# A change to a kernel

A Trainium2 kernel in raw Bass. Each change is traced through the code before it is run; then its result is given, and at the end why.

## The inputs

From the reference program:

~~~python
D_MODEL = 1024
BATCH = 1
SEQ = 512
DEPTH = 1
CHUNK = 64
N_LEFT_CHUNKS = 8
BAND = (N_LEFT_CHUNKS + 1) * CHUNK
A_HEADS = 8
A_HEAD_DIM = 64
A_WIDTH = A_HEADS * A_HEAD_DIM
REL_CLIP = 256
B_HEADS = 8
B_HEAD_DIM = 64
B_WIDTH = B_HEADS * B_HEAD_DIM
IDX_HEADS = 8
IDX_DIM = 32
TOPK_MAX = 256
Q_BLOCK = 128
ROPE_THETA = 500000.0
ROT_DIM_B = B_HEAD_DIM // 4
ROT_DIM_IDX = IDX_DIM // 4
EPS = 1e-6
NEG = -1e30
SPLIT_SIZES = (
    A_WIDTH, A_WIDTH, A_WIDTH, A_WIDTH,
    B_WIDTH, B_HEAD_DIM, B_HEAD_DIM, B_WIDTH,
    IDX_HEADS * IDX_DIM, IDX_DIM, IDX_HEADS,
    D_MODEL, D_MODEL,
)
IN_WIDTH = sum(SPLIT_SIZES)
DEPTH_2 = 2
N_MIXERS = 2
N_A_LAYERS = (DEPTH_2 + 1) // 2
N_B_LAYERS = DEPTH_2 // 2
HG_HEADS = 6
HG_KDIM = 128
HG_VDIM = 128
HG_CHUNK = 64
HG_F = HG_HEADS * HG_KDIM
HG_V = HG_HEADS * HG_VDIM
MLA_HEADS = 6
MLA_Q_LORA = 384
MLA_KV_LORA = 256
MLA_NOPE = 128
MLA_ROPE = 64
MLA_QK = MLA_NOPE + MLA_ROPE
MLA_VDIM = 128
ROPE_THETA_2 = 10000.0
MIX_W = 768
def setup_inputs(seed=0):
    out = dict(first_inputs(seed))
    for name, value in second_inputs(seed + 1).items():
        if name != "x":
            out[name + "_2"] = value
    return out
def setup_inputs(seed=0):
    import zlib
    import numpy as np
    out = dict(_drawn_inputs(seed))
    spreads = {}
    factors = {'norm_gain': 3.452,
     'b_merge': 8.0,
     'rel_bias': 5.569,
     'mix_norm_g_2': 3.402,
     'ffn_norm_g_2': 2.84,
     'mem_norm_g_2': 8.0,
     'mem_q_norm_g_2': 8.0,
     'mem_k_norm_g_2': 8.0,
     'conv_b_2': 2.913,
     'hg_lb_logits_2': 2.902,
     'hg_out_norm_g_2': 4.622,
     'mla_qa_norm_g_2': 8.0,
     'mla_kva_norm_g_2': 8.0,
     'mla_q_norm_g_2': 8.0,
     'mla_k_norm_g_2': 8.0}
    for name, (base, spread) in spreads.items():
        noise = np.random.default_rng([zlib.crc32(name.encode()), seed]).standard_normal(out[name].shape)
        drawn = base * np.exp(spread * noise) if base else spread * noise
        out[name] = __import__('jax').numpy.asarray(drawn.astype(out[name].dtype))
    for name, factor in factors.items():
        out[name] = (out[name] * factor).astype(out[name].dtype)
    return out
~~~

## The kernel

This version passes the check below. Parts that the changes do not touch are left out, as marked.

~~~python
import itertools
from contextlib import ExitStack
import numpy as np
import concourse.bass as bass
from concourse import mybir
F32 = mybir.dt.float32
F32R = mybir.dt.float32r
I32 = mybir.dt.int32
I8 = mybir.dt.int8
ALU = mybir.AluOpType
ACT = mybir.ActivationFunctionType
P = 128
TOK = 512
# ... lines 14 to 22 left out
DH = 64
NHEAD = 8
IDXH = 8
IDXD = 32
# ... lines 27 to 31 left out
RING = 4
# ... lines 33 to 46 left out
        self.slabs, self.banks, self.kts, self.empties = slabs, banks, kts, empties
        self.done = slabs[-1] + 1
    def bank(self, t=0):
        return PLACE[self.banks[t]]
def plan_stream():
    jobs, emptied, place, before, n, u, at_ = {}, [], [], [], 0, 0, 0
    count = {"act": 0, "dve": 0}
    latest = {}
    def add(name, nslab, nbank, kts, who, among=(0, 1, 2, 3)):
# ... lines 56 to 58 left out
        for _ in range(nbank):
# ... lines 60 to 62 left out
            at_ = at_ % len(among) + 1
# ... lines 64 to 77 left out
    at_ = 0
    for k in range(KD):
        add(f"za{k}", 1, 1, KD, "act", (2, 4))
    at_ = 0
# ... lines 82 to 99 left out
    at_ = 0
# ... lines 101 to 104 left out
    at_ = 0
# ... lines 106 to 128 left out
    at_ = 0
    add("uv0", 1, NT, 2, "act", (3, 2, 0, 1))
    at_ = 0
    add("uv1", 1, NT, 2, "act", (0, 1, 4, 3))
    at_ = 0
    ffn(1)
    return jobs, emptied, place, before, n
JOBS, EMPTIED, PLACE, BEFORE, NSLAB = plan_stream()
# ... lines 137 to 157 left out
HEADS, GROUPS = plan_heads()
# ... lines 159 to 177 left out
def build(nc, stream, xt_in, memt_in, pars, convp, consts, rope_tabs, toep, masks8, resets, cz_in, pos_in, out):
    with ExitStack() as ctx:
        BASE = 16512
        KB = 1024
        def at(name, shape, kb, dt=F32):
            return nc.alloc_sbuf_tensor_at(name, shape, dt, offset=BASE + int(kb * KB))
        def bank(name):
            return ctx.enter_context(nc.psum_tensor(name, [P, TOK], F32))
        def sem(name):
            return ctx.enter_context(nc.semaphore(name))
# ... lines 188 to 193 left out
        CONST = at("CONST", [P, 7, P], 80)
        IDENT, ONES, BONES, ROTB, ROTI, ROTM, CHB = (CONST[:, i, :] for i in range(7))
# ... lines 196 to 204 left out
        TMP = at("TMP", [P, 2, TOK], 110)
        ST = at("ST", [P, 32], 114)
        NR = at("NR", [P, NT, 1], 114.25)
        HR = at("HR", [P, 2, 24, 1], 114.375)
        KS = at("KS", [P, 1, NT], 114.625)
        MX8 = at("MX8", [P, 8], 114.75)
        A0 = 115
        QA = at("QA", [P, 4, TOK], A0 + 0)
# ... lines 213 to 218 left out
        IQ = at("IQ", [P, 2, TOK], A0 + 48)
        IK = at("IK", [P, TOK], A0 + 52)
        COSI = at("COSI", [P, TOK], A0 + 54)
        SINI = at("SINI", [P, TOK], A0 + 56)
        KBT = at("KBT", [P, TOK], A0 + 58)
        COSB = at("COSB", [P, TOK], A0 + 60)
        SINB = at("SINB", [P, TOK], A0 + 62)
        PT2 = at("PT2", [P, 2, TOK], A0 + 60)
        VB = at("VB", [P, NT, DH], A0 + 64)
# ... lines 228 to 233 stand in the diff
        KAS = at("KAS", [P, NHEAD, TOK], A0 + 0, F32R)
        KAL = at("KAL", [P, NHEAD, TOK], A0 + 71, F32R)
        KBH = at("KBH", [P, TOK], A0 + 56, F32R)
        KBL = at("KBL", [P, TOK], A0 + 90, F32R)
# ... lines 238 to 247 left out
        ROOT0 = at("ROOT0", [P, TOK], A0 + 88)
# ... lines 249 to 253 left out
        HB = at("HB", [P, HG, TOK], A0 + 0)
# ... lines 255 to 270 left out
        QN = at("QN", [P, MLH, TOK], A0 + 0)
        KN = at("KN", [P, MLH, TOK], A0 + 16)
# ... lines 273 to 303 left out
        HALF = [slice(0, DH), slice(DH, P)]
# ... lines 305 to 308 left out
        SC = [bank(f"SC{i}") for i in range(2)]
        TB = bank("TB")
        OB = bank("OB")
        DB = [DBS[:, i, :] for i in range(4)] + [TB[:, :]]
        RB = [TB, OB]
        RH = [RS, SB[:, 1, :]]
# ... lines 315 to 337 left out
        raw_in = [sem(f"raw_in{i}") for i in range(RING)]
# ... lines 339 to 342 left out
        slab_used = sem("slab_used")
        act_emptied = sem("act_emptied")
# ... lines 345 to 350 left out
        tabs_in = sem("tabs_in")
# ... lines 352 to 393 left out
        x_again = sem("x_again")
        rscaled = sem("rscaled")
        root_sq = sem("root_sq")
        sum_made = sem("sum_made")
# ... lines 398 to 406 stand in the diff
        ilog_done = sem("ilog_done")
        irelu_done = sem("irelu_done")
        iacc_done = sem("iacc_done")
        qk_done = sem("qk_done")
# ... lines 411 to 458 left out
        dve_chain = sem("dve_chain")
# ... lines 460 to 522 left out
        def steps_l():
            for j in range(0, MLH, 2):
                for i in range(NT):
                    for e in range(2):
# ... lines 527 to 529 left out
                        yield dict(rq=HR[:, GROUPS["qn"][0] % 2, c, :],
                                   both=HR[:, GROUPS["qn"][0] % 2, c - e:c - e + 2, 0], qk=[(QN[:, h, P * i:P * i + P], KN[:, h, 0:w]),
# ... lines 532 to 566 left out
        def _(sp):
            sp.dma_start(RAW[:, 0, :], stream[0]).then_inc(raw_in[0], 16)
            for k in range(0, KD, 2):
                sp.dma_start(X[:, k, :], xt_in[k]).then_inc(x_in[k], 16)
            sp.dma_start(RAW[:, 1, :], stream[1]).then_inc(raw_in[1], 16)
            sp.dma_start(CONST[:, :, :], consts).then_inc(consts_in, 16)
            for j in range(2, RING):
                sp.dma_start(RAW[:, j, :], stream[j]).then_inc(raw_in[j], 16)
            for i, t in enumerate((COSI, SINI, COSB, SINB)):
                sp.dma_start(t[:, :], rope_tabs[i]).then_inc(tabs_in, 16)
            sp.dma_start(CZ[:, :], cz_in).then_inc(tabs_in, 16)
            sp.dma_start(CW[:, :, :, :], convp).then_inc(tabs_in, 16)
            def load(j, n):
                sp.wait_ge(lo_done, n - RING + 1)
                sp.dma_start(RAW[:, j, :], stream[n]).then_inc(raw_in[j], 16)
            def loads(first, end):
                a, b = -(-first // RING), end // RING
                for n in range(first, a * RING):
                    load(n % RING, n)
                with sp.Fori(a, b) as it:
                    for j in range(RING):
                        sp.wait_ge(lo_done, it * RING + (j - RING + 1))
                        sp.dma_start(RAW[:, j, :], stream[bass.ds(it * RING + j, 1)].rearrange("o p n -> (o p) n")
                                     ).then_inc(raw_in[j], 16)
                for n in range(b * RING, end):
                    load(n % RING, n)
# ... lines 593 to 600 stand in the diff
                load(n % RING, n)
            sp.wait_ge(roped, 9)
            sp.wait_ge(act_emptied, EMPTIED[JOBS["uqr0"].banks[1]][1])
            swap(QRT, QR[:, 0:2, :], qr_turned[0])
            load((n + 1) % RING, n + 1)
            sp.wait_ge(act_emptied, EMPTIED[JOBS["uqr1"].banks[0]][1])
            swap(QRT2, QR[:, 2, :], qr_turned[1])
            loads(n + 2, NSLAB)
            for m in range(KD):
                sp.wait_ge(dve_emptied, EMPTIED[JOBS[f"dn1{m}"].banks[0]][1])
                sp.dma_start(out[m], X[:, m, :]).then_inc(out_done, 16)
            sp.wait_ge(out_done, 16 * KD)
        @block.gpsimd
        def _(pool):
# ... lines 615 to 619 left out
            def lows(first, end):
                a, b = -(-first // RING), end // RING
                if b <= a:
                    for n in range(first, end):
                        low(n % RING, n)
                    return
                for n in range(first, a * RING):
                    low(n % RING, n)
                with pool.Fori(a, b) as it:
                    for j in range(RING):
                        low(j, it * RING + j)
                for n in range(b * RING, end):
                    low(n % RING, n)
            def low_in_halves(n):
                a, b = slice(0, SLAB // 2), slice(SLAB // 2, SLAB)
                pool.wait_ge(hi_half, HALVED.index(n) + 1)
                nc.gpsimd.tensor_tensor(WL[:, n % SPLIT, a], RAW[:, n % RING, a], WH[:, n % SPLIT, a].bitcast(F32),
                                        ALU.subtract).then_inc(lo_half, 1)
                pool.wait_ge(hi_done, n + 1)
# ... lines 639 to 644 stand in the diff
                pool.wait_ge(qa_high, p + 1)
                nc.gpsimd.tensor_tensor(QAL[:, p, :], QA[:, p, :], QS[:, 2 * p, :].bitcast(F32),
                                        ALU.subtract).then_inc(qa_low, 1)
            def key_rest(p):
# ... lines 649 to 651 left out
            n = JOBS["qa3"].done
            lows(2, n)
            for p in range(4):
                low(n % RING, n)
                n += 1
                query_rest(p)
            low(n % RING, n)
            n += 1
            for p in KEY_ORDER:
                low(n % RING, n)
# ... lines 662 to 664 left out
            pool.wait_ge(roped, 4)
# ... lines 666 to 713 left out
        def _(pe):
            mm = nc.tensor.matmul
            def wait_empty(u):
                if BEFORE[u] is not None:
                    who, c = EMPTIED[BEFORE[u]]
                    pe.wait_ge(act_emptied if who == "act" else dve_emptied, c)
# ... lines 720 to 722 left out
            def feature_tiles(name, hi, lo, n=TOK, xready=None, inputs=None):
# ... lines 724 to 727 left out
                for k in range(job.kts):
# ... lines 729 to 741 left out
                    if k % 8 == 7 or k == job.kts - 1:
                        last.then_inc(slab_used, 1)
# ... lines 744 to 747 left out
            def packed_tiles(name, operands, part=None):
# ... lines 749 to 752 left out
                for a, (hi, lo) in enumerate(operands):
                    wait_empty(job.banks[a])
# ... lines 755 to 761 left out
                    if a == len(operands) - 1:
                        last.then_inc(slab_used, 1)
# ... lines 764 to 769 left out
            def token_tiles(name, hi, lo, n, tiles=NT, xready=None, part=None):
                job = JOBS[name]
                per = job.kts // len(job.slabs)
                for j, sl in enumerate(job.slabs):
                    s = sl % SPLIT
                    for kk in range(per):
# ... lines 776 to 782 left out
                        for t in range(tiles):
                            if k == 0:
                                wait_empty(job.banks[t])
# ... lines 786 to 792 left out
                        if kk == per - 1:
                            last.then_inc(slab_used, 1)
# ... lines 795 to 810 left out
            def norm_sum(q, n=TOK):
                pe.wait_ge(acc_done, ACC[q] + (KD - 1 if q in SQB else 1))
                if q == 3:
                    sum_cols(SC[0][:, 4:8], TMP[:, 1, 0:n], ONES[:, 0:1]).then_inc(ss_done, 1)
                else:
                    sum_cols(SC[0], PB[:, 0 if q in SQB else 2, 0:n], ONES[:, 0:1]).then_inc(ss_done, 1)
            def norm_spread(q, n=TOK):
                pe.wait_ge(rs_ready, rooted(q) + 1)
                if q == 3:
                    spread(OB, TMP[:, 0, 0:n]).then_inc(rs_spread, 1)
                else:
                    spread(SC[1], RS[:, 0:n]).then_inc(rs_spread, 1)
            def attention(seg, banks_read, beside=None, pieces=lambda k: 2 * (k >= 2), third=(), turned=()):
# ... lines 824 to 836 left out
                for k in range(n + 3 + late):
                    if k < n:
# ... lines 839 to 858 left out
                        for a, s in ([(a, s) for s in pair for a in parts] if pair[0]["kind"] == "m1" else itertools.product(parts, pair)):
                            last = mm(s["score"][:, 0:s["w"]], *s["qk"][a], start=(a == 0), stop=(a == len(s["qk"]) - 1))
# ... lines 861 to 870 left out
                    if 2 <= k < n + 2:
# ... lines 872 to 875 left out
                        for wait in turned if k == 2 else ():
                            pe.wait_ge(*wait)
                        for e, s in enumerate(pair):
                            pe.wait_ge(nrm_done, s["g"] + 1)
# ... lines 880 to 890 stand in the diff
                q0, names, m, nt = GROUPS[group]
                bank_, c0 = SUMS_AT[group]
                idxs = HEADS[names[a]][1]
                c = c0 + m * nt * a
                o, idx = bank_[:, c:c + m * nt], idxs[part]
                mat = BONES[:, 0:P:DH] if m == 2 else ONES[:, 0:1]
                sq = (TMP[:, int(names[a][2]) % 2, :] if group[:2] == "ho" else square_at(idx))[:, 0:P * nt]
                pe.wait_ge(hs_sq, idx + 1)
                if group == "qn":
                    o = bank_[:, c0 + 8 * (a // 2) + (a % 2) * (part == 0):c0 + 8 * (a // 2) + 8]
                    mat = BONES[:, 0:P:DH] if part else mat
                    sum_cols(o, sq, mat, part == 1 and a == 0, part == 0 and a == MLH - 1, 2).then_inc(hs_ss, 1)
                else:
                    sum_cols(o, sq, mat, part == 0, part == len(idxs) - 1).then_inc(hs_ss, 1)
            def head_spread(name, bank_=None):
# ... lines 906 to 911 left out
                src = HB[:, int(name[2]), :] if group[:2] == "ho" else RH[q % 2]
                if group == "mk":
                    c = slice(MEM * (q % 2), MEM * (q % 2) + MEM)
                    bank_, src = (SC[1], OB)[q // 2][:, c], RH[q // 2][:, c]
                spread(bank_ if bank_ is not None else (SC[1], OB)[q % 2], src[:, 0:n]).then_inc(hs_rb, 1)
            pe.wait_ge(zeros_set, 1)
            for _ in range(4):
                mm(OB[:, :], PT[:, 0, 0:P], PT[:, 0, :], start=True, stop=True)
            feature_job("vbiw", xh, xl, xready=0)
            feature_job("iq0", xh, xl)
            pe.wait_ge(consts_in, 16)
            for k, _ in enumerate(feature_tiles("iq1", xh, xl)):
                if k == 6:
                    norm_sum(0)
                    pe.wait_ge(*emptied("vbiw"))
                    for t in range(NT):
                        last = nc.tensor.transpose(TB[:, 128 * t:128 * t + 72], SQ[0:72, 1, P * t:P * t + P],
                                                   IDENT[0:72, 0:72])
                    last.then_inc(vb_turned, 1)
# ... lines 931 to 947 stand in the diff
                        r = slice(IDXD * h, IDXD * h + IDXD)
                        mm(LOGIT[h][:, 0:P * (i + 1)], IQ[r, four, P * i:P * i + P], IK[r, 0:P * (i + 1)],
                           start=True, stop=True).then_inc(ilog_done, 1)
                        n += 1
# ... lines 952 to 957 left out
            pe.wait_ge(*emptied("ka3", dve_emptied))
            pe.wait_ge(*emptied("va"))
            gates = itertools.chain(*(feature_tiles(k, xh, xl) for k in [f"za{k}" for k in range(KD)] + ["zb0"]))
            attention(segments["ab"], [], gates, lambda k: 2 if k < 32 else 1, turned=[emptied("gb3"), (roped, 8)])
# ... lines 962 to 1060 left out
            def output_spread(a):
                pe.wait_ge(*((ho_out, 4), (ho_out, 5), emptied("hg4", dve_emptied), (lv_cp, 59), (lv_cp, 60), (ho_out, 6))[a])
# ... lines 1063 to 1068 left out
            for h in range(HG):
                tiles = GATE_AT.get(h, [1, 2, 3, 4, 5, 7, 7, 8])
                for l in range(10):
                    if l:
                        level(h, l)
                    if h and l == 6:
                        if h == 1:
                            pe.wait_ge(*emptied("hg0", dve_emptied))
# ... lines 1077 to 1232 left out
        def _(act):
            A = nc.scalar.activation
            split_next = [0]
            def high(n, turn=0, turns=0):
                if n >= SPLIT:
                    act.wait_ge(slab_used, turn * turns + (n - SPLIT + 1))
                act.wait_ge(raw_in[n % RING], turn * (16 * turns // RING) + 16 * (n // RING + 1))
                if n in HALVED:
                    A(WH[:, n % SPLIT, 0:SLAB // 2], RAW[:, n % RING, 0:SLAB // 2], ACT.Copy).then_inc(hi_half, 1)
                    A(WH[:, n % SPLIT, SLAB // 2:], RAW[:, n % RING, SLAB // 2:], ACT.Copy).then_inc(hi_done, 1)
                else:
                    A(WH[:, n % SPLIT, :], RAW[:, n % RING, :], ACT.Copy).then_inc(hi_done, 1)
            def split_past(name):
                while split_next[0] < JOBS[name].done + SPLIT:
                    high(split_next[0])
                    split_next[0] += 1
# ... lines 1249 to 1252 left out
            def job_ready(name):
                split_past(name)
                act.wait_ge(slab_used, JOBS[name].done)
            def evac(name, dst, func=ACT.Copy, t=0, width=TOK, **kw):
                job_ready(name)
                A(dst, DB[JOBS[name].bank(t)][:, 0:width], func, **kw).then_inc(act_emptied, 1)
            def norm_squares(ni, src, ready, n=TOK, tiles=range(KD)):
                for k in tiles:
# ... lines 1261 to 1263 left out
                    A(SQ[:, k % 2, 0:n] if k else PB[:, 0, 0:n], src(k), ACT.Square).then_inc(sq_done, 1)
# ... lines 1265 to 1273 left out
            def late_tile(k, dk, b, gain, final=None):
# ... lines 1275 to 1281 left out
                A(flat(X[:, dk, :]), DB[b][:, :], ACT.Copy).then_inc(x_back, 1)
            def head_square(idx, src, n=TOK):
# ... lines 1284 to 1289 left out
                A(square_at(idx)[:, 0:n], src, ACT.Square).then_inc(hs_sq, 1)
# ... lines 1291 to 1299 left out
            def attention(seg, after=None, ending=None, outputs=False):
                n = len(seg)
                def high_out(pair):
                    for s in pair:
                        if s["last"]:
                            act.wait_ge(pv_done, s["g"] // 2 + 1)
                            A(YH1[:, s["grp"] + 6 * (s["kind"] == "m1"), :], s["bank"][:, :], ACT.Copy).then_inc(o_high, 1)
                for k in range(n + 1):
# ... lines 1308 to 1319 left out
                    if k >= 1:
# ... lines 1321 to 1326 left out
                        A(pt, tb, ACT.Copy).then_inc(pt_done, 1)
# ... lines 1328 to 1345 left out
            split_past("vbiw")
            norm_squares(0, lambda k: X[:, k, :], lambda k: None, tiles=(4, 5))
            split_past("iq0")
            norm_squares(0, lambda k: X[:, k, :], lambda k: None, tiles=(6, 7))
            job_ready("vbiw")
            act.wait_ge(acc_done, ACC[0] + KD - 1)
# ... lines 1352 to 1357 stand in the diff
            turned = TB[:, :].rearrange("p (t n) -> p t n", n=P)
            act.wait_ge(col_ready, 1)
            for t in range(NT):
                A(IW[:, t, :], turned[:, t, DH:DH + IDXH], ACT.Identity, scale=ST[:, 20 + t:21 + t])
# ... lines 1362 to 1374 stand in the diff
            def first_key_high(p):
                act.wait_ge(dve_emptied, EMPTIED[JOBS[f"ka{p}"].banks[0]][1])
                A(key_high(p, 0), KA[:, p, :], ACT.Copy).then_inc(ka_high, 1)
            def rows_to(out, src, done):
                act.dma_start(out.bitcast(F32), src.bitcast(F32)).then_inc(done, 16)
            low_half, high_half = HALF
            even, odd = slice(0, NHEAD, 2), slice(1, NHEAD, 2)
            split_past("qa0")
            split_past("qa1")
            act.wait_ge(xl_done, KD)
            n = 0
            for i in range(1, NT):
                w = P * (i + 1)
                for h in range(IDXH):
# ... lines 1389 to 1404 left out
                    if n in (4, 8):
                        split_past(f"qa{n // 4 + 1}")
                    elif n % 4 == 0:
                        split_past(f"ka{n // 4 - 3}")
# ... lines 1409 to 1414 stand in the diff
                first_key_high(p)
            while split_next[0] < JOBS["va"].done + SPLIT - 1:
                if split_next[0] == JOBS["va"].done:
                    act.wait_ge(ka_low, 2)
# ... lines 1419 to 1422 left out
            for t in range(NT):
                if t < NT - 1:
                    act.wait_ge(va_part, t + 1)
                else:
                    split_past("va")
                A(VA[:, t, :], DB[JOBS["va"].bank(t)][:, :], ACT.Identity, scale=NR[:, t, :]).then_inc(act_emptied, 1)
            act.wait_ge(ka_low, 4)
            for k in range(4):
                if k < 2:
                    for half in HALF:
                        rows_to((KAS, KAL)[k][half, odd, :], (KAS, KAL)[k][high_half, even, :], ka_moved)
                evac(f"qb{k}", QB[:, k, :], scale=DH ** -0.5)
# ... lines 1435 to 1437 left out
            def turn_rows(h):
                for to, at_ in ((DH * h, DH * h + 8), (DH * h + 8, DH * h)):
                    act.dma_start(QBT[to:to + 8, :, :], QB[at_:at_ + 8, :, :]).then_inc(qb_turned, 16)
            act.wait_ge(turn_clear, 1)
            act.wait_ge(act_emptied, EMPTIED[JOBS["qb3"].banks[0]][1])
# ... lines 1443 to 1447 left out
            def query_high(p):
                act.wait_ge(roped, 5 + p)
                for e, r in enumerate(HALF):
                    A(QS[r, 2 * p + e, :], QB[r, p, :], ACT.Copy).then_inc(qs_high, 1)
# ... lines 1452 to 1457 left out
            def next_bias(s):
                done, at_ = divmod(s["g"] // 2 - 5, 4)
# ... lines 1460 to 1467 left out
            act.wait_ge(act_emptied, EMPTIED[JOBS["za7"].banks[0]][1])
# ... lines 1469 to 1496 left out
            def memory_values(l):
                job_ready(f"mv{l}")
                for t in range(2):
                    A(MVT[l][:, t, :], DB[JOBS[f"mv{l}"].bank(t)][:, 0:MEM], ACT.Identity, scale=ST[:, 28 + t:29 + t]
                      ).then_inc(act_emptied, 1)
            def memory_squares(l):
                for k in range(2):
                    act.wait_ge(dve_emptied, EMPTIED[JOBS[f"mk{l}{k}"].banks[0]][1])
# ... lines 1505 to 1519 left out
            act.wait_ge(act_emptied, EMPTIED[JOBS["qm01"].banks[0]][1])
            for k in range(2):
                head_square(HEADS[f"qm0{k}"][1][0], QM[:, k, :])
            for k in range(HG):
# ... lines 1524 to 1530 left out
                A(HK[:, k, :], b[:, :], ACT.Sigmoid, scale=-1.0).then_inc(act_emptied, 1)
                if k in (1, 2):
                    A(QMS0[HALF[k - 1], k - 1:4:2, :], QM[HALF[k - 1], :, :], ACT.Copy).then_inc(qm0_high, 1)
                if k in (3, 4):
                    act.wait_ge(hs_done, HEADS["mk01"][0] + 1)
                    for half in (HALF[k - 3], HALF[4 - k]):
                        A(MKH0[half, k - 3:4:2, :], MKT[0][HALF[k - 3], :, :], ACT.Copy).then_inc(mk0_high, 1)
            for k in range(HG):
                if k == 4:
                    split_past("hq0")
                act.wait_ge(act_emptied, EMPTIED[JOBS[f"hf{k}"].banks[0]][1])
                A(HB[:, k, :], HB[:, k, :], ACT.Ln, scale=LBC[:, 30 + k:31 + k], bias=LBC[:, 24 + k:25 + k]).then_inc(hf_ln, 1)
            for k in range(HG):
                split_past(f"hq{k}")
                act.wait_ge(rscaled, HG + k + 1)
                A(HQ[:, k, :], DB[JOBS[f"hq{k}"].bank()], ACT.Silu).then_inc(act_emptied, 1)
            def values(k, tiles=range(NT)):
                for t in tiles:
                    A(HV[:, t, 384 * k:384 * k + 384], DB[JOBS[f"hv{k}"].bank(t)][:, 0:384], ACT.Identity,
                      scale=ST[:, 24 + t:25 + t]).then_inc(act_emptied, 1)
            def next_slab(s):
# ... lines 1552 to 1556 left out
                if s["g"] % 2 and k == 3:
                    act.wait_ge(slab_used, JOBS["hv0"].done)
# ... lines 1559 to 1624 left out
            def tail(l, ni):
# ... lines 1626 to 1631 left out
                with act.Fori(0, FF // 2) as it:
                    for jj in range(2):
# ... lines 1634 to 1642 left out
                        act.wait_ge(dve_emptied, it * 4 + (EMPTIED[u0 + 2 * jj][1]))
# ... lines 1644 to 1659 left out
            def evacuated(name, t=0):
                act.wait_ge(act_emptied, EMPTIED[JOBS[name].banks[t]][1])
# ... lines 1662 to 1677 left out
            for h in range(3):
                act.wait_ge(ukn_part, h + 1)
                A(KN[:, h, :], DB[JOBS["ukn0"].bank(h)], ACT.Copy).then_inc(act_emptied, 1)
# ... lines 1681 to 1690 left out
            for e, r in enumerate(HALF):
                for half in (r, HALF[1 - e]):
                    A(MKH1[half, e:4:2, :], MKT[1][r, :, :], ACT.Copy).then_inc(mk_high, 1)
            evac("qm11", QM1[:, 1, :])
            evacuated("qm11")
            for p in range(2):
                for e, r in enumerate(HALF):
                    A(QMS1[p][r, e, :], QM1[r, p, :], ACT.Copy).then_inc(qm_high, 1)
            for k in range(2):
                head_square(HEADS[f"qm1{k}"][1][0], QM1[:, k, :])
            def key_factors(*heads):
                for h in heads:
                    q = spread_of(f"kn{h}")
                    act.wait_ge(hs_rb, q - 1)
                    A(RH[q % 2].rearrange("p (t n) -> p t n", n=P) if q % 2 else RS[:, :].rearrange("p (t n) -> p t n", n=P),
                      HR[:, GROUPS["kn"][0] % 2, NT * h:NT * h + NT, :].broadcast_to([P, NT, P]), ACT.Copy).then_inc(hs_bc, 1)
            for k in range(3):
# ... lines 1708 to 1710 left out
                A(QR[:, k, :], b[:, :], ACT.Identity, scale=col("qn", 1)).then_inc(act_emptied, 1)
            def rope_high(k):
                act.wait_ge(roped, 10 + k)
                for e, r in enumerate(HALF):
                    A(QRS[2 * k + e][r, :], QR[r, k, :], ACT.Copy).then_inc(qr_high, 1)
            def keys_high(k):
                for h in (2 * k, 2 * k + 1):
                    act.wait_ge(hs_done, HEADS[f"kn{h}"][0] + 1)
                    A(KRH[:, h, :], KRD[:, h, :], ACT.Copy).then_inc(kr_high, 1)
# ... lines 1720 to 1740 left out
            def head_values(k):
                act.wait_ge(slab_used, JOBS[f"uv{k}"].done)
                for t in range(NT):
                    A(MV[:, t, 384 * k:384 * k + 384], DB[JOBS[f"uv{k}"].bank(t)][:, 0:384], ACT.Identity,
                      scale=VSCALE[:, t:t + 1]).then_inc(act_emptied, 1)
# ... lines 1746 to 1761 left out
        def _(dve):
            V = nc.vector
            chain = [0]
            def link(ins):
                chain[0] += 1
                ins.then_inc(dve_chain, 1)
                dve.wait_ge(dve_chain, chain[0])
# ... lines 1769 to 1780 left out
            def first_scaled(name):
                dve.wait_ge(slab_used, JOBS[name].done)
                b = DB[JOBS[name].bank()]
                V.tensor_tensor(b, b, ROOT0[:, :], ALU.mult).then_inc(xscaled, 1)
            def first_out(name, dst, scale=1.0):
                dve.wait_ge(slab_used, JOBS[name].done)
                V.scalar_tensor_tensor(dst, DB[JOBS[name].bank()], scale, ROOT0[:, :], ALU.mult, ALU.mult).then_inc(dve_emptied, 1)
            def split_out(hi, lo, src, signal=None):
                link(V.tensor_copy(hi, src))
                last = V.tensor_tensor(lo, src, hi.bitcast(F32), ALU.subtract)
                if signal is None:
# ... lines 1792 to 1804 stand in the diff
                                       ).then_inc(dve_emptied, 1)
                if not isinstance(k, int) or k:
                    dve.wait_ge(squared, k)
                for bank_, sq in sums:
                    last = V.tensor_tensor(bank_[:, :], bank_[:, :], sq[:, b % 2, :], ALU.add)
# ... lines 1810 to 1815 left out
            def head_copy(group, a, dst):
                g, names, m, nt = GROUPS[group]
                w = m * nt
                c = slice(w * a, w * a + w)
                V.tensor_copy(dst[:, 0:P * nt].rearrange("p (t n) -> p t n", n=P // m),
                              HR[:, g % 2, c, :].broadcast_to([P, w, P // m])).then_inc(hs_bc, 1)
            def head_root(name, n=TOK):
                q = spread_of(name)
                dve.wait_ge(hs_rb, q - q % 2 + 2 if name[:2] == "mk" else q + 1)
                if name[:2] == "mk":
                    return (SC[1], OB)[q // 2][:, MEM * (q % 2):MEM * (q % 2) + MEM]
                return (SC[1], OB)[q % 2][:, 0:n]
            def group_out(s):
                dve.wait_ge(pv_done, s["g"] // 2 + 1)
                p, src = s["grp"], s["bank"][:, :]
                if s["kind"] in "ab":
# ... lines 1832 to 1834 left out
                    src = TMP[:, 0, :]
# ... lines 1836 to 1838 left out
                else:
                    t = p + 6 * (s["kind"] == "m1")
                    dve.wait_ge(o_high, LATENT_OUT[t] - 10)
                    V.tensor_tensor(YL1[:, t, :], src, YH1[:, t, :].bitcast(F32), ALU.subtract).then_inc(o_out, 1)
# ... lines 1843 to 1846 left out
                V.tensor_tensor(low, src, hi[:, t, :].bitcast(F32), ALU.subtract).then_inc(o_out, 1)
                if src is not s["bank"]:
                    dve.wait_ge(o_out, s["group"] + 1)
            def attention(seg, beside=None, keep=False, between=None):
# ... lines 1851 to 1861 left out
                for k in range(n + 4 + late):
# ... lines 1863 to 1866 left out
                    if k < n:
# ... lines 1868 to 1878 left out
                        if "rq" in s:
                            dve.wait_ge(score_read, s["g"] + 1 - SCALED0)
                            least = ST[:, s["g"] % 4 - 1:s["g"] % 4 + 1]
                            V.scalar_tensor_tensor(least, least, -1.0, s["both"], ALU.mult, ALU.mult).then_inc(bm_done, 2)
# ... lines 1883 to 1919 left out
            link(V.tensor_tensor(mx, lg[0], lg[1], ALU.max))
            link(V.tensor_tensor(mx, mx, lg[2], ALU.max))
            for j in range(2):
                link(V.tensor_tensor(LBC[:, 6 * j:6 * j + 6], lg[j], mx, ALU.subtract))
# ... lines 1924 to 1929 stand in the diff
            link(V.reciprocal(mx, mx))
            link(V.tensor_tensor(lb, LBC[:, 0:6], mx, ALU.mult))
            link(V.tensor_scalar(om, lb, -1.0, 1.0, ALU.mult, ALU.add))
            c1, c2 = COLS["final_gain"][0], COLS["mix0"][0]
            link(V.tensor_tensor(GAINQK, col("qn"), col("kn"), ALU.mult))
            for l in range(2):
# ... lines 1936 to 1951 stand in the diff
                w = P * (i + 1)
                sc = MB[:, off:off + w]
                for h in range(IDXH):
                    dve.wait_ge(irelu_done, n + 1)
# ... lines 1956 to 1962 left out
                    if n in (4, 8):
                        first_out(f"qa{n // 4 + 1}", QA[:, n // 4 + 1, :], DH ** -0.5)
                    elif n % 4 == 0:
                        first_out(f"ka{n // 4 - 3}", KA[:, n // 4 - 3, :])
# ... lines 1967 to 1989 left out
            def gates_scaled(k):
                if k and k % 4 == 0:
                    first_scaled(f"za{k // 4 - 1}")
                if k == 0:
                    dve.wait_ge(kb_high, 1)
                    V.tensor_tensor(KBL[:, :], KBT[:, :], KBH[:, :].bitcast(F32), ALU.subtract).then_inc(kb_low, 1)
# ... lines 1996 to 2003 left out
            for k in range(KD):
                first_scaled(f"zb{k}")
                j = JOBS[f"pab{k}"]
                dve.wait_ge(slab_used, j.done)
                dve.wait_ge(za_gate, k + 1)
                V.tensor_tensor(TMP[:, 0, :], DB[j.bank()][:, :], ZA[:, k, :], ALU.mult).then_inc(dve_emptied, 1)
                dve.wait_ge(act_emptied, EMPTIED[JOBS[f"zb{k}"].banks[0]][1])
                V.tensor_tensor(TMP[:, 1, :], DB[j.bank(1)][:, :], SQ[:, k % 2, :], ALU.mult).then_inc(dve_emptied, 1)
                dve.wait_ge(dve_emptied, EMPTIED[j.banks[1]][1])
# ... lines 2013 to 2020 left out
            for k in range(KD):
                j = JOBS[f"o1_{k}"]
                dve.wait_ge(slab_used, j.done)
# ... lines 2024 to 2041 left out
            V.tensor_copy(PB[:, 2, :], TB[:, :]).then_inc(acc_done, 1)
            V.tensor_copy(TMP[:, 1, :], OB[:, :]).then_inc(acc_done, 1)
            def memory_keys(l):
                for k in range(2):
                    j = JOBS[f"mk{l}{k}"]
                    dve.wait_ge(slab_used, j.done)
# ... lines 2048 to 2057 left out
            for src, dst in ((24, RS), (20, TMP[:, 0, :])):
                V.tensor_copy(dst[:, 0:TOK].rearrange("p (t n) -> p t n", n=P),
                              ST[:, src:src + 4].rearrange("p (t o) -> p t o", o=1).broadcast_to([P, NT, P])).then_inc(rs_ready, 1)
# ... lines 2061 to 2070 left out
            def root_scaled(name):
                dve.wait_ge(slab_used, JOBS[name].done)
# ... lines 2073 to 2403 left out
def host_layout(inputs):
# ... lines 2405 to 2408 left out
    qa, ka, va, ga, qb, kb, vb, gb, iq, ik, iw, za, zb = (w_in[:, o[i]:o[i + 1]] for i in range(13))
# ... lines 2410 to 2497 left out
        for half in range(2):
# ... lines 2499 to 2501 left out
    def rotation(head, rot, sign):
        m, half = np.zeros((P, P), np.float32), rot // 2
# ... lines 2504 to 2513 left out
    def rope_table(head, rot):
        half = rot // 2
# ... lines 2516 to 2525 left out
    at_ = 256 + np.minimum(part - c_ + TOK - P, 256)
# ... lines 2527 to 2551 left out
~~~

## The check

Each version is built for the chip and then run in the instruction-level simulator with its race detector on. The run must end, and the outputs must be finite and agree with the reference within bounds. A version can fail by a data race, a semaphore race, a deadlock, NaN or inf, wrong values, a read of memory that it has not written, or a refusal by the build. The simulator fills memory that was never written with NaN and refuses most reads of bytes that still belong to an earlier tile. The race detector takes semaphore waits and drains, with what follows from them, as order. Queue order serves between TensorE's matmuls and transposes, except in the row-tile case below; on another engine it does not order a compute instruction's write after an earlier compute instruction's read, whatever the distance. It also counts as data races, when nothing orders them, two engines on one PSUM bank and 32-partition quadrant, reads included; two matmuls from different row tiles of one tiling mode into one bank and quadrant; and two Pool instructions in which different Q7 cores both read or both write the same 16 partitions, the cores being counted from each operand's start partition. A wait on an engine's compute instruction covers its earlier compute instructions. Most reads of SBUF or PSUM bytes last written under another tensor's name are refused, padding included.

## Change 1, to the kernel above

~~~diff
--- before.py
+++ after.py
@@ -228,6 +228,8 @@
         IW = at("IW", [P, NT, IDXH], A0 + 65)
         MB = at("MB", [P, 1152], A0 + 66)
         ZA = at("ZA", [P, KD, TOK], A0 + 71)
+        IXT = at("IXT", [P, 4, TOK], A0 + 71)
+        IQT, IKT, KBTT = IXT[:, 0:2, :], IXT[0:IDXD, 2, :], IXT[0:DH, 3, :]
         QBT = at("QBT", [P, 4, TOK], 100)
         QS = at("QS", [P, NHEAD, TOK], 0, F32R)
         QAL = at("QAL", [P, 4, TOK], A0 + 0, F32R)
@@ -398,9 +400,16 @@
         x_back = sem("x_back")
         squared = sem("squared")
         scaled = sem("scaled")
-        rot_done = sem("rot_done")
         turn_clear = sem("turn_clear")
         qb_turned = sem("qb_turned")
+        ix_clear = sem("ix_clear")
+        iq_turned = [sem(f"iq_turned{i}") for i in range(2)]
+        ik_turned = sem("ik_turned")
+        kb_turned = sem("kb_turned")
+        ik_made = sem("ik_made")
+        ik_spread = sem("ik_spread")
+        kb_made = sem("kb_made")
+        kb_spread = sem("kb_spread")
         kp_turned = sem("kp_turned")
         qr_turned = [sem(f"qr_turned{i}") for i in range(2)]
         roped = sem("roped")
@@ -593,8 +602,23 @@
             def swap(out, src, done):
                 for to, at_ in TURNED:
                     sp.dma_start(out[to:to + 32], src[at_:at_ + 32]).then_inc(done, 16)
+            def turn(out, src, step, half, done):
+                for at_ in range(0, src.shape[0], step):
+                    for a, b in ((at_, at_ + half), (at_ + half, at_)):
+                        sp.dma_start(out[a:a + half], src[b:b + half]).then_inc(done, 16)
+            for n in range(RING, 2 * RING):
+                load(n % RING, n)
+            sp.wait_ge(ix_clear, 1)
+            sp.wait_ge(act_emptied, EMPTIED[JOBS["iq0"].banks[0]][1])
+            turn(IQT[:, 0, :], IQ[:, 0, :], IDXD, IDXD // 8, iq_turned[0])
+            sp.wait_ge(ik_made, 1)
+            turn(IKT, IK[0:IDXD, :], IDXD, IDXD // 8, ik_turned)
+            sp.wait_ge(act_emptied, EMPTIED[JOBS["iq1"].banks[0]][1])
+            turn(IQT[:, 1, :], IQ[:, 1, :], IDXD, IDXD // 8, iq_turned[1])
+            sp.wait_ge(act_emptied, EMPTIED[JOBS["ikb"].banks[0]][1])
+            turn(KBTT, KBT[0:DH, :], DH, DH // 8, kb_turned)
             n = JOBS["uqn0"].slabs[0]
-            loads(RING, n)
+            loads(2 * RING, n)
             sp.wait_ge(gain_done, 1)
             swap(KPT, KPR, kp_turned)
             for n in range(n, n + 4):
@@ -639,6 +663,7 @@
                 nc.gpsimd.tensor_tensor(WL[:, n % SPLIT, b], RAW[:, n % RING, b], WH[:, n % SPLIT, b].bitcast(F32),
                                         ALU.subtract).then_inc(lo_done, 1)
             s0 = JOBS["hg0"].slabs[0]
+            nc.gpsimd.memset(IXT[:, :, :], 0.0).then_inc(ix_clear, 1)
             pool.wait_ge(lo_done, 1)
             low_in_halves(1)
             def query_rest(p):
@@ -880,11 +905,6 @@
                             for t in range(s["w"] // P):
                                 last = nc.tensor.transpose(tb[:, e, P * t:P * t + P], PROB[s["g"] % 4][:, P * t:P * t + P], IDENT)
                         last.then_inc(tr_done, 1)
-            def rotate(r, mat, src, ready):
-                pe.wait_ge(*ready)
-                if r >= 2:
-                    pe.wait_ge(roped, r - 1)
-                mm(RB[r % 2][:, :], mat, src, start=True, stop=True).then_inc(rot_done, 1)
             def emptied(name, by=act_emptied, t=-1):
                 return by, EMPTIED[JOBS[name].banks[t]][1]
             def head_sum(group, a, part=0):
@@ -931,17 +951,15 @@
             norm_spread(0)
             feature_job("ikb", xh, xl)
             pe.wait_ge(vb_turned, 2)
-            rotate(0, ROTI, IQ[:, 0, :], emptied("iq0"))
-            rotate(1, ROTI, IQ[:, 1, :], emptied("iq1"))
             feature_job("qa0", xh, xl)
-            rotate(2, ROTI, IK[:, :], emptied("ikb"))
-            rotate(3, ROTB, KBT[:, :], emptied("ikb"))
             feature_job("qa1", xh, xl)
             n = 0
             fill = ["qa2", "qa3", "ka0", "ka1", "ka2", "ka3"]
-            pe.wait_ge(roped, 4)
+            pe.wait_ge(ik_spread, 3)
             for i in range(1, NT):
                 for four in range(IDXH // 4):
+                    if i == 1:
+                        pe.wait_ge(roped, 2 + four)
                     if n:
                         pe.wait_ge(irelu_done, n)
                     for h in range(4):
@@ -1352,6 +1370,7 @@
             A(SQ[0:72, 1, :], DB[JOBS["vbiw"].bank()][0:72, :], ACT.Copy).then_inc(act_emptied, 1)
             norm_std(0)
             evac("iq0", IQ[:, 0, :])
+            split_past("iq1")
             act.wait_ge(lb_e, 1)
             A(LBC[:, 0:18], LBC[:, 0:18], ACT.Exp).then_inc(lb_e, 1)
             act.wait_ge(vb_turned, 1)
@@ -1362,13 +1381,15 @@
                 last = A(VB[:, t, :], turned[:, t, 0:DH], ACT.Identity, scale=NR[:, t, :])
             last.then_inc(vb_turned, 1)
             evac("iq1", IQ[:, 1, :])
-            job_ready("ikb")
+            act.wait_ge(slab_used, JOBS["ikb"].done)
             both = DB[JOBS["ikb"].bank()]
-            for a in range(P // IDXD):
-                A(IK[IDXD * a:IDXD * a + IDXD, :], both[DH:DH + IDXD, :], ACT.Copy)
-            for half in HALF:
-                last = A(KBT[half, :], both[0:DH, :], ACT.Copy)
-            last.then_inc(act_emptied, 1)
+            A(IK[0:IDXD, :], both[DH:DH + IDXD, :], ACT.Copy).then_inc(ik_made, 1)
+            A(KBT[0:DH, :], both[0:DH, :], ACT.Copy).then_inc(act_emptied, 1)
+            split_past("ikb")
+            split_past("qa0")
+            act.wait_ge(roped, 2)
+            for a in range(1, P // IDXD):
+                A(IK[IDXD * a:IDXD * a + IDXD, :], IK[0:IDXD, :], ACT.Copy).then_inc(ik_spread, 1)
             def first_query_high(p):
                 act.wait_ge(dve_emptied, EMPTIED[JOBS[f"qa{p}"].banks[0]][1])
                 A(QS[:, 2 * p, :], QA[:, p, :], ACT.Copy).then_inc(qa_high, 1)
@@ -1409,6 +1430,8 @@
             act.wait_ge(roped, 4)
             for p in range(2):
                 act.dma_start(TP[:, p, :, :], toep[p]).then_inc(toep_in[p], 16)
+            A(KBT[DH:P, :], KBT[0:DH, :], ACT.Copy).then_inc(kb_spread, 1)
+            act.wait_ge(kb_spread, 1)
             A(KBH[:, :], KBT[:, :], ACT.Copy).then_inc(kb_high, 1)
             act.wait_ge(qa_in, 48)
             for p in KEY_ORDER[:2]:
@@ -1792,13 +1815,13 @@
                     link(last)
                 else:
                     last.then_inc(signal, 1)
-            def rope(r, x, cos, sin, turned, ready):
+            def rope(r, x, cos, sin, turned, ready, rows=slice(0, P)):
                 dve.wait_ge(*ready)
                 if r:
                     dve.wait_ge(roped, r)
-                link(V.tensor_tensor(TMP[:, 0, :], turned, sin, ALU.mult))
+                link(V.tensor_tensor(TMP[rows, 0, :], turned, sin, ALU.mult))
                 link(V.tensor_tensor(x, x, cos, ALU.mult))
-                V.tensor_tensor(x, x, TMP[:, 0, :], ALU.add).then_inc(roped, 1)
+                V.tensor_tensor(x, x, TMP[rows, 0, :], ALU.add).then_inc(roped, 1)
             def late_low(k, dk, b, gain, sums=((SC[1], SQ),)):
                 dve.wait_ge(x_back, k + 1)
                 V.scalar_tensor_tensor(flat(XL[:, dk, :]), DB[b], gain, flat(XH[:, dk, :]).bitcast(F32), ALU.mult, ALU.subtract
@@ -1924,6 +1947,12 @@
             V.tensor_tensor(LBC[:, 12:18], lg[2], mx, ALU.subtract).then_inc(lb_e, 1)
             link(V.tensor_copy(ROOT0[:, :], SC[1][:, :]))
             V.tensor_scalar(ST[:, 20:24], NR[:, :, 0], float(IDXH ** -0.5 * IDXD ** -0.5), None, ALU.mult).then_inc(col_ready, 1)
+            for table in (COSI, SINI, COSB, SINB):
+                link(V.tensor_tensor(table[:, :], table[:, :], ROOT0[:, :], ALU.mult))
+            ik, kb = slice(0, IDXD), slice(0, DH)
+            rope(0, IQ[:, 0, :], COSI[:, :], SINI[:, :], IQT[:, 0, :], (iq_turned[0], 16 * 8))
+            rope(1, IK[ik, :], COSI[ik, :], SINI[ik, :], IKT, (ik_turned, 16 * 2), ik)
+            first_out("qa0", QA[:, 0, :], DH ** -0.5)
             dve.wait_ge(lb_e, 2)
             link(V.tensor_tensor(mx, LBC[:, 0:6], LBC[:, 6:12], ALU.add))
             link(V.tensor_tensor(mx, mx, LBC[:, 12:18], ALU.add))
@@ -1936,16 +1965,8 @@
                 link(V.tensor_tensor(GAINM[l], col(f"mq{l}"), col(f"mk{l}"), ALU.mult))
             link(V.tensor_tensor(GAIN2, PAR[:, c1:c1 + KD], PAR[:, c2:c2 + KD], ALU.mult))
             V.tensor_scalar(mx, om, float(P ** -0.5), None, ALU.mult).then_inc(lb_done, 1)
-            dve.wait_ge(tabs_in, 16 * 6)
-            for table in (COSI, SINI):
-                link(V.tensor_tensor(table[:, :], table[:, :], ROOT0[:, :], ALU.mult))
-            rope(0, IQ[:, 0, :], COSI[:, :], SINI[:, :], TB[:, :], (rot_done, 1))
-            rope(1, IQ[:, 1, :], COSI[:, :], SINI[:, :], OB[:, :], (rot_done, 2))
-            for table in (COSB, SINB):
-                link(V.tensor_tensor(table[:, :], table[:, :], ROOT0[:, :], ALU.mult))
-            first_out("qa0", QA[:, 0, :], DH ** -0.5)
-            rope(2, IK[:, :], COSI[:, :], SINI[:, :], TB[:, :], (rot_done, 3))
-            rope(3, KBT[:, :], COSB[:, :], SINB[:, :], OB[:, :], (rot_done, 4))
+            rope(2, IQ[:, 1, :], COSI[:, :], SINI[:, :], IQT[:, 1, :], (iq_turned[1], 16 * 8))
+            rope(3, KBT[kb, :], COSB[kb, :], SINB[kb, :], KBTT, (kb_turned, 16 * 2), kb)
             first_out("qa1", QA[:, 1, :], DH ** -0.5)
             n, off = 0, 0
             for i in range(1, NT):
~~~

### Trace

1. Hunks in order.
- Layout: IXT at A0+71, 8 KB, with views IQT, IKT and KBTT; it overlaps ZA and KAL.
- Semaphores: `rot_done` goes; `ix_clear`, `iq_turned[2]`, `ik_turned`, `kb_turned`, `ik_made`, `ik_spread`, `kb_made` and `kb_spread` come.
- SP: slabs 4..7 are loaded, then row-swap DMAs into IXT, then `loads(2 * RING, n)`.
- Pool: a memset of IXT.
- PE: `rotate` and its four matmuls into TB/OB go; the `roped` 4 wait becomes `ik_spread` 3 plus `roped` 2/3.
- ACT: IK and KBT are evacuated to their first rows only, replicas are made after rope, and the splits move.
- DVE: `rope` takes rows; the table scaling, ropes and `first_out("qa0")` move; `dve.wait_ge(tabs_in, 16 * 6)` goes.

2. IXT space and contents. 4 x 512 x 4 B = 8 KB per partition, from A0+71 to A0+79. The memset covers all 128 partitions. SP waits `ix_clear` 1 before any swap DMA, so memset precedes DMA, and DVE waits on the DMAs. All reads go through views of IXT, so the name matches. The next printed overlay is KAL, written for keys by Pool after `ka_high`. ACT issues `first_key_high` after `act.wait_ge(roped, 4)`, which follows rope 3's read of KBTT. Overlays in omitted lines cannot be checked.

3. Swap counts. For IQ, `range(0, 128, 32)` gives 4 blocks x 2 DMAs = 8, and DVE waits `16 * 8`. Half = 32//8 = 4, matching ROT_DIM_IDX = 8. For IK, one block gives 2 DMAs and the wait is 32. For KBT, step 64 and half 8 match ROT_DIM_B = 16: 2 DMAs, wait 32. Each wait is the full total of its own semaphore, so no partial completion can meet it.

4. Are unrotated rows and signs right? Unrotated rows of IXT are 0.0, so they add nothing. The sign must sit in the sine table. `turn_rows` for QB is likewise an unsigned swap into QBT, while KBT used `ROTB` with the same SINB. The bodies of `rope_table` and `rotation` are left out; nothing printed contradicts a signed table.

5. Can SP deadlock before slab 8? One slab holds eight k tiles: vbiw 0, iq0 1, iq1 2, ikb 3, qa0 4, qa1 5. The SPLIT value is not printed; taking 2, `split_past("iq1")` reaches high(4), needing `slab_used` 3 and raw slab 4. PE finishes iq1 after `norm_sum(0)`, which depends on nothing later in ACT. `split_past("ikb")` reaches high(5) and `split_past("qa0")` high(6), both with slabs already loaded in the 4..7 loop. SP's waits are on iq0, `ik_made`, iq1 and ikb, all issued by ACT before those later splits. The moved high(4) wait needs only iq1. No cycle appears.

6. ACT waits `roped` 2 before replicating IK. DVE reaches rope 1 through `iq_turned[0]` and `ik_turned`, the latter issued by SP after `ik_made`. `first_out("qa0")` then needs slab 4, which PE can run because `vb_turned` 2 was already signalled. `lb_e` 2 was given earlier by ACT's Exp. This closes too.

7. PE reads of IQ and IK. `ik_spread` 3 covers rows 32..127. For i = 1, four = 0 waits `roped` 2 (IQ tile 0 and IK), and four = 1 waits `roped` 3 (IQ tile 1). Later i inherit both. Dropping `roped` 4 leaves TB: its last reader was ACT's transposed copy, closed by `pe.wait_ge(vb_turned, 2)`. SC[1] was read into ROOT0 before rope 0. OB no longer has a DVE reader.

8. KBT's upper half: ACT copies it after `roped` 4, then waits `kb_spread` 1 before KBH reads all of it. KBH lies over SINI at A0+56, whose last printed use is rope 2, also before `roped` 4. The ikb bank is read by two ACT copies, and the increment is on the second, which covers the first.

9. Operands: the new DVE operands in IK/IKT/COSI/TMP and KBT/KBTT/COSB/TMP all start at partition 0, so no quadrant mismatch arises. ACT may write IK from partition 32, 64 or 96.

10. What gates the table scaling now? The tables arrive by `sp.dma_start(t[:, :], rope_tabs[i]).then_inc(tabs_in, 16)`. Formerly DVE waited `tabs_in` 96 immediately before `V.tensor_tensor(table, table, ROOT0)`. The new loop over COSI, SINI, COSB and SINB follows `link(V.tensor_copy(ROOT0[:, :], SC[1][:, :]))` and the `col_ready` instruction, with no printed wait on `tabs_in`.

11. Does anything else order it? The chain to ROOT0 comes from x, the norm sums, RS and SC[1]. Waits on `raw_in`, `x_in` and `consts_in` concern other transfers. SP only issues the table DMAs before slab 4, and issue is not completion. The Trainium skill's DMA page says that DMAs sharing an engine or queue are unordered in completion and that only the full semaphore count shows landed data. `iq_turned` could not stand in here, since it is waited on only after the scaling.

12. `link` orders DVE with itself alone. So the DMA write and DVE's read and rewrite of all four tables are unordered. An earlier `tabs_in` wait in the omitted DVE lines 1883 to 1919 could close it. The printed work after them uses logits, and the old code placed the 96 wait exactly before the first printed table use, so such an earlier wait is not shown.

13. Weighing: the swap, the spreads and the slab schedule all close on printed waits. The removed `tabs_in` wait leaves the table scaling unordered against four DMA writes on every schedule, even where the bytes happen to land in time. NaN or stale values would be only a timing consequence. The forecast is a data race on COSI first, with an unseen earlier wait as the remaining doubt.

Verdict before the run: it fails with a data race (chance of passing: 19 in 100).

### Result

The version failed with a data race.

~~~text
RaceCondition: Single-core race (core 0)
READ(COSI_80) without proper synchronization with prior op WRITE(COSI_80) that updates tabs_in to 16, but this READ only waited on tabs_in >= 0. The prior op is SDMA packets on HWDGE queue of SP (qSPDynamicHW) engines 0,1,2,3,4,5,6,7,8,9,10,11,12,13,14,15 (#9 on engine 0).
Prior Instruction I-182 :  SP DMACopy out=[dt.float32@COSI_80_set:[[512, 128], [1, 512]]] in=[dt.float32@in_rope_dram_set:[[512, 128], [1, 512]]] queue=qSPDynamicHW mode=Copy oob_is_err=True cce_op=AluOpType.bypass single_packet=False ant_dge_precooked=True  update:S[tabs_in]+=16
Current Instruction I-9807 : DVE TensorTensor out=[dt.float32@COSI_80_set:[[512, 128], [1, 512]]] in=[dt.float32@COSI_80_set:[[512, 128], [1, 512]], dt.float32@ROOT0_109_set:[[512, 128], [1, 512]]] op=AluOpType.mult  update:S[dve_chain]++1
~~~

## Trying a fix

Steps 10 to 12 of the trace found this fault. The write is SP's DMA I-182 into COSI_80, which takes `tabs_in` to 16; the read is DVE's scaling I-9807, which only waited on `tabs_in` >= 0. The repair must put the deleted wait for `16 * 6` before the moved loop.

~~~diff
--- before.py
+++ after.py
@@ -1948,4 +1948,5 @@
             link(V.tensor_copy(ROOT0[:, :], SC[1][:, :]))
             V.tensor_scalar(ST[:, 20:24], NR[:, :, 0], float(IDXH ** -0.5 * IDXD ** -0.5), None, ALU.mult).then_inc(col_ready, 1)
+            dve.wait_ge(tabs_in, 16 * 6)
             for table in (COSI, SINI, COSB, SINB):
                 link(V.tensor_tensor(table[:, :], table[:, :], ROOT0[:, :], ALU.mult))
~~~

Six DMAs share `tabs_in`, so 96 is its full total and covers all four tables, plus `CZ` and `CW` for later DVE work. SP issues them before any of its waits, so the earlier wait adds no cycle. The remaining risk is a second fault hidden by the first: an early user of the bytes under `IXT`, the left-out `LOGIT` banks now that `roped` 4 is gone, or table signs. The printed chains close, which favours a pass. Chance of passing: 77 in 100.

The patched version passed the check.

The pass confirms that the full `tabs_in` wait before the loop suffices for the simulator's check, and that the overlaps under `IXT`, the `LOGIT` banks and the table signs, left-out lines on which the forecast could only guess, bring no failure there; the patched version was not run on a chip. The patch cures the fault and keeps the whole change. Its wait also covers `CZ` and `CW`, which the loop does not read, because they share the semaphore.

## Why change 1 failed

The message reports that DVE's scaling read COSI with only `tabs_in` >= 0 waited on. The rule comes from the Trainium skill's DMA page: only the full completion count shows landed data, and transfers in flight may mix their increments on one semaphore. Before the change `dve.wait_ge(tabs_in, 16 * 6)` stood directly before the first printed use of the tables; the change deleted it and moved the scaling earlier with no wait in its place. A chip has the same hazard: the transfers are issued early and may usually land in time, but nothing guarantees it.

The trace in hindsight. Steps 10 to 12 decided it, and they hold: they found the deleted `tabs_in` wait, showed that neither ROOT0's chain nor `iq_turned` replaces it, and led to COSI as the first table.

Step 12 left open an earlier wait in omitted DVE lines; `tabs_in >= 0` settles that there is none. Step 5 assumed that SPLIT is 2. Steps 2 and 4 leaned on unprinted overlays and on the sine table's signs, and step 7 did not print the banks of `LOGIT`. The patched version, which differs by the one wait and passes, settles the outcome of those points for the simulator, though not the value of SPLIT.

To carry over. When a block that begins with a DMA wait is removed and its work moves earlier on the same engine, check that a wait for the full count, or order that follows from one, still stands before the first access to the transferred data. A chain from other inputs need not order that transfer; ROOT0's chain here did not.
